# A change to a kernel

A Trainium2 kernel in Tile. Each change is traced through the code before it is run; then its result is given, and at the end why.

## The inputs

From the reference program:

~~~python
D_MODEL = 2048
BATCH = 1
SEQ = 512
DEPTH = 1
DEC_BATCH = 1
DEC_SEQ = 64
PAST_LEN = 128
CHUNK = 64
N_META = 16
Q_BLOCK = 128
EPS = 1e-6
N_DIFF_HEADS = 8
DIFF_HEAD_DIM = 64
DIFF_V_DIM = 2 * DIFF_HEAD_DIM
D_DIFF_QK = N_DIFF_HEADS * 2 * DIFF_HEAD_DIM
D_DIFF = N_DIFF_HEADS * DIFF_V_DIM
DIFF_SCALE = DIFF_HEAD_DIM ** -0.5
N_MLA_HEADS = 8
MLA_NOPE_DIM = 128
MLA_ROPE_DIM = 64
MLA_V_DIM = 128
MLA_Q_LORA = 512
MLA_KV_LORA = 256
D_MLA = N_MLA_HEADS * MLA_V_DIM
MLA_SCALE = (MLA_NOPE_DIM + MLA_ROPE_DIM) ** -0.5
ROPE_THETA = 10000.0
D_MIX = D_DIFF + D_MLA
D_IN = 2 * D_DIFF_QK + D_DIFF + MLA_Q_LORA + MLA_KV_LORA + MLA_ROPE_DIM
OFF_K = D_DIFF_QK
OFF_V = 2 * D_DIFF_QK
OFF_CQ = OFF_V + D_DIFF
OFF_CKV = OFF_CQ + MLA_Q_LORA
OFF_KR = OFF_CKV + MLA_KV_LORA
REL_BUCKETS = 32
REL_MAX_DIST = 128
D_FF = ((8 * D_MODEL // 3 + 255) // 256) * 256
kernel_name = 'hymba_diff_mla_streaming_encoder_step'
~~~

The reference program's inputs, by name, type and shape:

~~~text
x_prompt: float32 [1, 512, 2048]
x_sample: float32 [1, 64, 2048]
cache_diff_k: float32 [1, 1, 128, 8, 2, 64]
cache_diff_v: float32 [1, 1, 128, 8, 128]
cache_mla_ckv: float32 [1, 1, 128, 256]
cache_mla_krope: float32 [1, 1, 128, 64]
meta_tokens: float32 [16, 2048]
rel_bias: float32 [32, 8]
norm_attn_g: float32 [1, 2048]
w_in: float32 [1, 2048, 3904]
diff_lambda: float32 [1, 4, 64]
diff_subln_g: float32 [1, 128]
mla_q_norm_g: float32 [1, 512]
mla_w_uq: float32 [1, 512, 1536]
mla_kv_norm_g: float32 [1, 256]
mla_w_ukv: float32 [1, 256, 2048]
w_out: float32 [1, 2048, 2048]
norm_ffn_g: float32 [1, 2048]
ffn_w_gate: float32 [1, 2048, 5632]
ffn_w_up: float32 [1, 2048, 5632]
ffn_w_down: float32 [1, 5632, 2048]
final_norm_g: float32 [2048]
~~~

## The kernel

This version passes the check below. Parts that the changes do not touch are left out, as marked.

~~~python
import itertools
import math
from contextlib import ExitStack
import numpy as np
import concourse.bass as bass
import concourse.tile as tile
from concourse import mybir
from concourse._compat import with_exitstack
F32 = mybir.dt.float32
F32R = mybir.dt.float32r
AF = mybir.ActivationFunctionType
ALU = mybir.AluOpType
AX = mybir.AxisListType
PSUM = bass.MemoryType.PSUM
DRAM = bass.MemoryType.DRAM
P = 128
D = 2048
KC = D // P
SEQ, NM, NS, PAST = 512, 16, 64, 128
OWN = NS + NM
TQ = SEQ + NS
T = NM + TQ
TH = T // 2
TP = T + PAST
QH = TQ // 2
# ... lines 26 to 30 left out
FC = FF // P
# ... lines 32 to 43 left out
        self.slots = {}
    def bank(self, name, bufs):
        self.slots[name] = [0.0] * bufs
# ... lines 47 to 54 left out
    def spawn(self, rank, gen, after=()):
# ... lines 56 to 79 left out
    def matmul(self, out, lhsT, rhs, start, stop):
        n = int(np.prod(rhs.shape[1:]))
        self.streams.now += max(n, 256) * (0.00042 if rhs.dtype == F32R else 0.00168)
        self.tc.keep_in_program_order(self.pe.matmul(out, lhsT, rhs, start=start, stop=stop))
# ... lines 84 to 103 left out
):
    nc = tc.nc
    V, S, Q, G = Engine(tc, nc.vector), Engine(tc, nc.scalar), Engine(tc, nc.sync), nc.gpsimd
    st = Streams()
    PE = OrderedTensorEngine(tc, st)
# ... lines 109 to 112 left out
    def load(dst, src):
        Q.dma_start(dst, src)
# ... lines 115 to 120 left out
        V.tensor_tensor(lo, src, f32(hi), op=ALU.subtract)
    def split(hi, lo, src):
        S.activation(hi, src, AF.Copy)
        sub_lo(lo, src, hi)
    def split_scaled(hi, lo, src, g):
        S.activation(hi, src, AF.Copy, scale=g)
        V.scalar_tensor_tensor(lo, src, g, f32(hi), op0=ALU.mult, op1=ALU.subtract)
    def rsqrt(r, v):
        S.activation(r, v, AF.Ln)
        S.activation(r, r, AF.Exp, scale=-0.5)
        V.tensor_tensor(v, v, r, op=ALU.mult)
        V.scalar_tensor_tensor(v, v, -0.5, r, op0=ALU.mult, op1=ALU.mult)
        V.scalar_tensor_tensor(r, v, 1.5, r, op0=ALU.add, op1=ALU.mult)
# ... lines 134 to 137 left out
        wh = pool.tile([P, kcs, cols], F32R, name="wh", tag="wh", bufs=WH_BUFS)
        wl = pool.tile([P, kcs, cols], F32R, name="wl", tag="wl", bufs=WH_BUFS)
# ... lines 140 to 164 left out
            w = wp.tile([P, 8, P], F32R, name="wh", tag="wh", bufs=WH_BUFS)
# ... lines 166 to 172 left out
    def probabilities_times_values(pt_b, p5, vkeys, vpast, pool, tbanks, pso, pace, done, own_bank=True):
        def evac(name, src, rows, cols):
            hi = pool.tile([P, cols], F32R, name=name + "h", tag="pkh", bufs=3)
# ... lines 176 to 188 left out
        last = []
        for g, blocks in enumerate((((0, 0), (0, 1), (0, 2), (0, 3)), ((1, 0), (1, 1), (1, 2), (1, 3)),
# ... lines 191 to 209 left out
            if g < 2:
                last = [(g, pair, 0)]
            elif g == 2:
                last = [(2, cut(pair, P, 0, 384), P), (4, cut(pair, NM, 384, 512), 384)]
            else:
                last = [(3, cut(pair, P, 0, 256), 256)]
# ... lines 216 to 236 left out
    def scores(b, sp, passes, bank=0):
# ... lines 238 to 242 left out
        pieces = [(bank, W, k0)] if flat else [(0, W // 2, 0), (1, W // 2, W // 2)]
        for at, w, k0 in pieces:
# ... lines 245 to 290 left out
    with ExitStack() as ph:
# ... lines 292 to 323 left out
        with tc.tile_pool(name="xn", bufs=1) as xn, tc.tile_pool(name="xc", bufs=1, side="right") as xc:
# ... lines 325 to 340 left out
            junk = xn.tile([P, 512], F32, name="junk")
            xt_in = {}
            def load_x(cg, c0=0, c1=512, other=()):
                cs = slice(cg * 512 + c0, cg * 512 + c1)
# ... lines 345 to 357 left out
            def transpose_x(kc):
                cg, k = kc // 4, kc % 4
                if kc in (0, 2):
                    room = sbig("pxt").rearrange("p a b -> p (a b)")
                    parts = [(room[:, 0:T], slice(0, T))]
                    outs = [room[:, o:o + n] for o, n in tok]
                else:
                    main, rest = tbank("pxa"), pso.tile([P, 512], F32, name="pxb", tag="po")
                    parts = [(main, slice(0, SEQ)), (rest[:, 0:OWN], slice(SEQ, T))]
# ... lines 367 to 389 left out
            def piece(store_, i, p, names, dtype):
                tiles = []
                for name in names:
                    if i:
                        tiles.append(xn.tile([P, 4, P], dtype, name=name, tag=f"{name}{i}", bufs=2))
# ... lines 395 to 578 left out
        def values(h, z, vh, vl):
# ... lines 580 to 584 left out
            def keep(na, nb):
                split(vh[:, 0:4, :], vl[:, 0:4, :], na)
                split(vh[0:OWN, 4, :], vl[0:OWN, 4, :], nb)
            yield from natural(z, nv_p[:, c], nv_s[:, c], keep)
            yield 1.5
        def diff_attend(h, khs, kl, vh, vl):
            bias = ap.tile([P, 528], F32, name="bias")
            load(bias, skewed(h, 127, P, 528))
            G.memset(bias[0:64, 464:528], -BIG)
            bias5 = ap.tile([NS, P + NS], F32, name="bias5")
            load(bias5[:, 0:NS], skewed(h, 527, NS, NS))
            load(bias5[:, NS:NS + P], skewed(h, 399, NS, P))
            yield 3.0
            for b in range(5):
# ... lines 599 to 601 left out
                for c in range(2):
# ... lines 603 to 605 left out
                    asked.append(scores(b, sp, list(zip(qs[h % 2][c], (khs[c], kl))), c))
                    if flat and not c:
                        continue
                    for c in range(2) if flat else (c,):
# ... lines 610 to 613 left out
                        V.tensor_tensor_reduce(
                            out=vw(e[0:n, 0:W]), in0=view, in1=vw(bt), op0=ALU.add, op1=ALU.min,
                            scale=-1.0, scalar=3e38, accum_out=nm[0:n])
                        S.activation(e[0:n, 0:W], e[0:n, 0:W], AF.Exp, bias=nm[0:n], scale=-1.0,
                                     accum_out=ls[0:n, c:c + 1])
                        es.append(e)
# ... lines 620 to 629 left out
            scored[h]["done"] = True
# ... lines 631 to 637 left out
            S.activation(sq, o32, AF.Square)
# ... lines 639 to 641 left out
            for i in range(2):
                PE.matmul(pq[:, i, 0:QH], ones, sq[:, i * QH:(i + 1) * QH], start=True, stop=True)
            V.tensor_scalar(hv(sq, TQ), ev(pq, QH), 1.0 / P, EPS, op0=ALU.mult, op1=ALU.add)
# ... lines 645 to 649 left out
            else:
                yield [released[h]]
                mix_rooms(h)
                split(mixh[h], mixl[h], o32)
            st.give("sp", 1.7)
            yield 2.0
        def key_latent_norm():
            pq = yield from sum_squares("sp", zs[4:6], ztile)
            v = ztile("v")
            V.tensor_scalar(hv(v), ev(pq), 1.0 / KVL, EPS, op0=ALU.mult, op1=ALU.add)
# ... lines 660 to 665 left out
            for j in range(5):
# ... lines 667 to 669 left out
                for i in range(2):
                    PE.transpose(pn[0:n, i * P:(i + 1) * P], zs[4 + i][:, o:o + n], ident)
# ... lines 672 to 682 left out
        scored = [dict(done=False) for _ in range(H)]
        def latent_tile(i):
# ... lines 685 to 692 left out
            if i == 6:
                t = ztile()
                S.activation(hv(t[both[0], :]), ev(ps[both[1]]), AF.Copy)
                V.tensor_tensor(hv(t[both[0], :]), hv(t[both[0], :]), ev(ps[both[0]]), op=ALU.add)
                for r in both:
                    V.tensor_tensor(zs[i][r, :], t[both[0], :], rb[both[0], :], op=ALU.mult)
            elif i > 3:
                V.tensor_tensor(hv(zs[i]), ev(ps), hv(rb), op=ALU.mult)
                if i == 5:
                    key_norm.append(st.spawn(2, key_latent_norm()))
# ... lines 703 to 705 left out
        def projections():
# ... lines 707 to 752 left out
            for g in range(4):
# ... lines 754 to 757 left out
                for k in range(4):
                    kc = 4 * g + k
                    for j in range(2):
                        c = slice(j * P, (j + 1) * P)
                        mm3([ps[j][:, 0, 0:QH], ps[j][:, 1, 0:QH]], wh[:, k, c], wl[:, k, c],
                            halves(xsq[kc][0]), halves(xsq[kc][1]), kc == 0, kc == KC - 1)
# ... lines 764 to 771 left out
            normed.append(st.spawn(0, query_norm()))
            st.spawn(20, heads())
            mixing.append(st.spawn(30, mix_out(first_out)))
# ... lines 775 to 781 left out
        def query_latent(i, z):
            cqh[i], cql[i] = (zl.tile([P, TQ], F32R, name=f"cq{w}{i}", tag=f"q{i // 2}{i % 2}{t}")
                              for w, t in zip("hl", "sz"))
            if i == 0:
                sqs[0] = values_room("vl", "sqs", F32).rearrange("p a b -> p (a b)")[:, 0:TQ]
                S.activation(sqs[0], z, AF.Square)
            else:
                sq = ztile("sq")[:, 0:TQ] if i == 3 else ap.tile([P, TQ], F32, name="sq")
                S.activation(sq, z, AF.Square)
                G.tensor_tensor(sqs[0], sqs[0], sq, op=ALU.add)
            split_scaled(cqh[i], cql[i], z, gq[:, i:i + 1])
        mixh, mixl = [None] * H, [None] * H
        released = [dict(done=False) for _ in range(KC)]
# ... lines 795 to 797 left out
        def release(kc):
            released[kc]["done"] = True
            if kc < H - 1:
                assert att[kc]["done"]
                mix_rooms(kc)
                load(f32(mixl[kc]), mspill[kc])
                S.activation(mixh[kc], f32(mixl[kc]), AF.Copy)
                V.tensor_tensor(mixl[kc], f32(mixl[kc]), f32(mixh[kc]), op=ALU.subtract)
            elif kc == 8:
                for name, w, src in (("cos", "h", c_cos), ("sin", "l", c_sin)):
                    at_x[name] = x_room(kc, w, name, F32)
                    load(at_x[name], src)
# ... lines 810 to 813 left out
            elif kc in (12, 13):
                i = kc - 12
                oth = slice(64 - i * 64, 128 - i * 64)
                rq.append([x_room(kc, "hl"[j], f"rq{i}{'sm'[j]}")[:, 0:TQ] for j in range(2)])
                load(f32(rq[i][1][oth, :]), qmask[oth, :])
        def query_norm():
            yield 6.0
            v = ztile("v")[:, 0:TQ]
            for i in range(2):
                c = slice(i * QH, (i + 1) * QH)
                yield from st.take("tp")
                pq = tbank("pq")
                PE.matmul(pq[:, 0:QH], ones, sqs[0][:, c], start=True, stop=True)
                V.tensor_scalar(v[:, c], pq[:, 0:QH], 1.0 / QL, EPS, op0=ALU.mult, op1=ALU.add)
# ... lines 828 to 831 left out
        def rope(dst, z):
            n = z.shape[1]
            c = slice(T - n, T)
# ... lines 835 to 840 left out
            V.tensor_tensor(dst, dst, t, op=ALU.add)
        sign = az.tile([P, 1], F32, name="sign")
        load(sign, c_rot)
        rk, ch, cl, rq = [], [], [], []
        def latent_keys():
# ... lines 846 to 848 left out
            ch.extend([keys_room("kh0", "ch0"), keys_room("kh1", "ch1")])
            cl.extend([keys_room("kl", "cl0"), values_room("vh", "cl1").rearrange("p a b -> p (a b)")[:, 0:TP]])
            rk.extend([rkh, rkl])
            cache = ap.tile([P, 4, P], F32, name="cache", tag="na")
            load(cache[:, 0:2, :], cache_ckv.rearrange("p (a c) -> p a c", a=2))
            for r in both:
                load(cache[:, 2, r], cache_kr)
            for i in range(2):
                oth = slice(64 - i * 64, 128 - i * 64)
                load(f32(rkl[i][oth, :]), kmask[oth, :])
            for i in range(2):
                split(ch[i][:, 0:T], cl[i][:, 0:T], zs[4 + i])
# ... lines 861 to 863 left out
            for i in range(3):
                PE.transpose(pk[:, i * P:(i + 1) * P], cache[:, i, :], ident)
            for i in range(2):
                split(ch[i][:, T:TP], cl[i][:, T:TP], pk[:, i * P:(i + 1) * P])
# ... lines 868 to 882 left out
            for j, (o, n) in enumerate(tok):
                PE.transpose(pn[0:n, j * DH:(j + 1) * DH], kr[both[0], o:o + n], ident[0:DH, 0:DH])
# ... lines 885 to 892 left out
            keyed.update(done=True)
        keyed = dict(done=False)
        named = dict(done=False)
        aq, probs = [], []
        def latent_room():
# ... lines 898 to 900 left out
            aq.append(ph.enter_context(tc.tile_pool(name="aq", bufs=1, side="right", reuse_waits="tile")))
            for i in range(2):
# ... lines 903 to 907 left out
                probs.append((pb, p5))
            for i, tag in enumerate(("vl", "vh", "vl")):
                km_rooms.append(values_room(tag, f"km{i}").rearrange("p a b -> p (a b)")[:, 0:TP])
            km_rooms.append(aq[0].tile([P, TP], F32R, name="km3"))
            kw.append(aq[0].tile([P, 4, P], F32R, name="kw"))
            named["done"] = True
        km_rooms, kw = [], []
        def mix_out(first_out):
            for i in range(KC):
                if i == KC - HELD:
# ... lines 918 to 932 left out
                load(x, xspill[i])
                V.tensor_tensor(hv(x, TQ), hv(x, TQ), ev(ps, QH), op=ALU.add)
                store(x1spill[i], x)
                st.give(bank, 1.5)
        prepared = dict(done=False)
# ... lines 938 to 953 left out
        turns = itertools.cycle(((9, "l"), (11, "h")))
        def weights4(src, shape, whole=True):
            n = int(np.prod(shape[1:]))
            def tile_at(k, w, dtype):
                t = x_room(k, w, "mw", dtype)[:, 0:n]
                if len(shape) == 3:
                    return t.rearrange("p (k c) -> p k c", k=shape[1])
                return t.rearrange("p (k a c) -> p k a c", k=shape[1], a=shape[2])
            wr = tile_at(*next(turns), F32)
            for k in range(shape[1]):
                load(wr[:, k], src[:, k])
            wh, wl = (tile_at(10, w, F32R) for w in "hl") if whole else (kw[0][:, 0:2, :], kw[0][:, 2:4, :])
            split(wh, wl, wr)
# ... lines 967 to 980 left out
        def pair_values(j):
# ... lines 982 to 984 left out
            for i, (o, n) in enumerate(tok + [(T, PAST)]):
# ... lines 986 to 990 left out
                split(vh[0:n, i, :], vl[0:n, i, :], pv[0:n, 0:256])
                st.give("tp", 1.6)
                yield 0.5
            valued[j].update(done=True, v=(vh, vl))
        def queries_keys(h):
# ... lines 996 to 998 left out
            split(qnh, qnl, z)
# ... lines 1000 to 1010 left out
            split(kv3(kmh), kv3(kml), ps[:, :, 0:TPH])
            st.give("ps", 2.5)
            return (qnh, qnl), (kmh, kml)
        def latent_attend(h, qn, km):
# ... lines 1015 to 1017 left out
            for b in range(5):
# ... lines 1019 to 1025 left out
                V.tensor_reduce(nm[0:n], view, axis=AX.XY if len(view.shape) == 3 else AX.X, op=ALU.max, negate=True)
                S.activation(vw(e[0:n, 0:W]), view, AF.Exp, bias=nm[0:n], scale=1.0, accum_out=ls[0:n])
# ... lines 1028 to 1032 left out
            asked[h]["done"] = True
# ... lines 1034 to 1036 left out
            c = slice(i * P, (i + 1) * P)
            if h < H - 1:
                o32 = x_room(9, "h", "o32", F32)[:, 0:TQ]
                done = lambda po, lo_, hi_: S.activation(o32[:, lo_:hi_], po, AF.Copy)
            else:
                done = lambda po, lo_, hi_: split(lath[h][:, lo_:hi_], latl[h][:, lo_:hi_], po)
            tbanks = [("tp", tbank)] + [("sp", lambda: sbig("tp2")[:, 0, :])] * (h == H - 1)
            yield from probabilities_times_values(
                pb, p5, [(vh[:, t, c], vl[:, t, c]) for t in range(5)],
                (vh[:, 5, c], vl[:, 5, c]), aq[0], tbanks, pso, 1.0 * (h == H - 1), done, own_bank=h < H - 1)
# ... lines 1047 to 1051 left out
        def out_weights(n, wr, wh, wl):
            split(wh, wl, wr)
# ... lines 1054 to 1057 left out
        def fetch(n):
            if n < 2 * KC:
# ... lines 1060 to 1064 left out
        parts_in = [dict(done=False) for _ in range(4 + H)]
        def first_outputs():
            yield [parts_in[4]]
            for j in range(2):
                yield from st.take("ps")
                ps = pjt()
                early.append([ps[:, i, 0:QH] for i in range(2)])
# ... lines 1072 to 1076 left out
        def tail():
# ... lines 1078 to 1083 left out
            rows = [rw.tile([P, TQ], F32R, name="rows", tag="rows", bufs=2) for _ in range(2)]
# ... lines 1085 to 1091 left out
            def room(tag):
                return ma.tile([P, 4, P], F32R, name=tag, tag=tag, bufs=2)
            def four(t):
                return t[:, 0:4 * P].rearrange("p (k c) -> p k c", k=4)
            rooms = [[four(t) for t in rows], [room("wh"), room("wl")], [room("wh"), room("wl")],
                     [four(ma.tile([P, TQ], F32R, name="xg", tag="xg", bufs=2)) for _ in range(2)]]
# ... lines 1098 to 1105 left out
            for part in ("w0", 0, "w2", 1, 2, 3, "w1", "w3", 4, 5, 6):
# ... lines 1107 to 1117 left out
                e["done"] = True
        lat = [None] * H
        asked = [dict(done=False) for _ in range(H)]
        valued = [dict(done=False) for _ in range(H // 2)]
        def heads():
# ... lines 1123 to 1140 left out
            prepared["done"] = True
# ... lines 1142 to 1145 left out
        S.ordered = V.ordered = False
    PE = nc.tensor
    bc, close_bc = pool("bc", "right")
# ... lines 1149 to 1152 left out
    CHAIN = ((1, "a"), (5, "b"), (6, "a"), (2, "c"), (7, "a"), (3, "b"), (4, "a"))
    WIDE = ((1, "a"), (2, "c"), (4, "d"), (5, "b"), (6, "a"), (3, "b"), (7, "a"))
# ... lines 1155 to 1158 left out
    def operand_tile(m, p):
        b = bc.tile([P, 2, QH], F32R, name=f"b{p}_{m}")
        operands[m, p] = (b[:, 0, :], b[:, 1, :])
        return b
    def operand(m, p, src):
        operand_tile(m, p)
        hi, lo = operands[m, p]
        pin(S.activation(hi, src, AF.Copy))
        pin(V.tensor_tensor(lo, src, f32(hi), op=ALU.subtract))
# ... lines 1168 to 1178 left out
            yield
    def load_raw(pool, src, r0, nk, c0, bufs, tag="raw"):
        r = pool.tile([P, nk, 256], F32, name="raw", tag=tag, bufs=bufs)
        load(r, src[r0:r0 + nk * P, c0:c0 + 256].rearrange("(k p) c -> p k c", p=P))
        return r
    pm_cm = tc.tile_pool(name="pm4", bufs=4, space=PSUM, reuse_waits="tile")
    pm = pm_cm.__enter__()
# ... lines 1186 to 1191 stand in the diff
            if n == 8:
                return both
# ... lines 1194 to 1206 stand in the diff
        for i in range(max(len(xs), len(ys))):
            m = min(x[i].shape[1] for x in (xs, ys) if len(x) > i)
            pick = lambda z: z[i] if len(z) > i and z[i].shape[1] == m else z[0][:, k:k + m, :]
            engine.tensor_tensor(w[:, k:k + m, :], pick(xs), pick(ys), op=op)
            k += m
        return w
    def quadrants(raws):
        vs = [r.rearrange("p (m t) (f c) -> p t f m c", t=2, f=2) for r in raws]
        return sum(v.shape[3] for v in vs), [[v[:, t, f] for v in vs] for f in range(2) for t in range(2)]
    def winograd(wpool, spool, raws, slots, take, banks=None, engine=V, step=lambda: None, stag=("ws", 3),
                 chain=(), ready=None, made=None, plan=None):
        first, last = not banks, take is not None
        banks = {} if banks is None else banks
# ... lines 1220 to 1222 left out
        def lhs(p):
            if p in ready:
                return ready[p]
            if p in (1, 2, 4):
                return split_weights(wpool, n, {1: a11, 2: a12, 4: a22}[p])
            if p not in made:
                made[p] = {
                    5: lambda: subtotal(spool, stag, n, G, ALU.add, a21, a22),
# ... lines 1231 to 1233 left out
            return split_weights(wpool, n, [made[p]])
        shared = {}
        for i, (p, name) in enumerate(chain or [(p, p) for p in ORDER]):
            new = name not in shared
            if first:
                shared[name] = banks[p] = shared[name] if not new else pmt()[:, 0:QH]
            wh, wl = lhs(p)
# ... lines 1241 to 1251 stand in the diff
            if plan:
                plan(i, lhs)
            step()
    for m in range(8):
        for p in ORDER:
            bc.tile([P, 2, QH], F32, name=f"b{p}_{m}")
    def last_room(p):
        return bc.tile([P, 2, QH], F32, name=f"b{p}_7")
    last_rooms = {p: last_room(p) for p in ORDER[:6]}
    making = iter(())
    def output_half(i, ps, hf, n):
        mix_times(i, ps, range(4 * hf, 4 * hf + 4))
        ws.pop(2 * i + hf)
        fetch(n)
        for _ in range(2):
            next(making, None)
    def square(i, x):
        S.activation(sq2 if i == 0 else rb2, x, AF.Square)
        if i:
            G.tensor_tensor(sq2, sq2, rb2, op=ALU.add)
    for i in range(KC):
        x = ma.tile([P, TQ], F32, name="x", tag="x", bufs=3)
        load(x, x1spill[i])
# ... lines 1275 to 1278 left out
        elif i < KC - 2:
            ps = [pmt()[:, 0:QH] for _ in range(2)]
            for hf in range(2):
                output_half(i, ps, hf, 2 * i + hf + 2 if (i, hf) != (KC - 3, 1) else 2 * KC - 2)
        elif i == KC - 2:
            last = [[pmt()[:, 0:QH] for _ in range(2)] for _ in range(2)]
            for hf, j in itertools.product(range(2), range(2)):
                output_half(i + j, last[j], hf, 2 * KC - 3 + 2 * j if not hf else 2 * KC)
            close_mx()
            fw, close_fw = pool("fw", "right")
            fr, close_fr = pool("fr", "right")
            V.ordered = S.ordered = True
            n, (a11, a12, a21, a22) = quadrants([raw0])
            made = {5: subtotal(ma, ("wr", WR_BUFS), n, G, ALU.add, a21, a22)}
            ready = {p: split_weights(fw, n, a) for p, a in ((1, a11), (2, a12))}
            ps = last[0]
        else:
            ready.update({p: split_weights(fw, n, a) for p, a in ((4, a22), (5, [made[5]]))})
            made[6] = subtotal(ma, ("wr", WR_BUFS), n, V, ALU.subtract, [made[5]], a11)
            ps = last[1]
        for xi, pi in zip(halves(x), ps):
            V.tensor_tensor(xi, xi, pi, op=ALU.add)
        if i == KC - 1:
# ... lines 1302 to 1308 left out
        S.activation(xg, x, AF.Copy, scale=gF[:, i:i + 1])
        if i % 2:
            if m < 7:
                sums = [last_rooms[p][:, m % 2, :] for p in (5, 6, 4, 3)]
            else:
                sums = [ma.tile([P, QH], F32, name="bs", tag="bs", bufs=4) for _ in range(4)]
            making = token_operands(m, xe, xg, *sums)
            next(making)
        if i < KC - 1:
# ... lines 1318 to 1320 left out
        if i == 2:
            raw0 = load_raw(rw, w_gate, 0, 8, 0, 1)
# ... lines 1323 to 1326 left out
    banks0 = {}
    raw1 = load_raw(fr, w_gate, 1024, 8, 0, 2)
    ready1 = {}
    def first_plan(i, lhs):
        if i in (1, 3):
            ready.update({p: lhs(p) for p in ((6, 3), (7,))[i // 2]})
            next(making)
# ... lines 1334 to 1336 left out
    winograd(fw, ma, [raw0], range(4), None, banks0, stag=("wr", WR_BUFS), ready=ready, made=made, plan=first_plan)
    for _ in making:
        pass
    square(KC - 1, x)
    V.ordered = S.ordered = False
# ... lines 1342 to 1344 left out
    def combined(c11, c12, c21, c22, chain):
        s = {}
        copied = {1: c11, 5: c22, 6: c12, 4: c21}
        added = {2: (c11,), 7: (c22,) if chain is CHAIN else (c22, c21), 3: (c12,)}
        def take_sums(p, banks):
            if p in copied:
                S.activation(copied[p], banks[p], AF.Copy)
            else:
                for c in added[p]:
                    V.tensor_tensor(c, c, banks[p], op=ALU.add)
        if chain:
            return take_sums
        def take(p, banks):
            if p == 1:
                room = fb.tile([P, 2, QH], F32, name="s", tag="parts", bufs=2)
                s.update({1: room[:, 0, :], 2: room[:, 1, :]})
                S.activation(s[1], banks[1], AF.Copy)
            elif p == 6:
                V.tensor_tensor(s[2], s[1], banks[6], op=ALU.add)
                V.tensor_tensor(c12, s[2], banks[5], op=ALU.add)
            elif p == 3:
                V.tensor_tensor(c12, c12, banks[3], op=ALU.add)
            elif p == 7:
                V.tensor_tensor(s[2], s[2], banks[7], op=ALU.add)
                V.tensor_tensor(c22, s[2], banks[5], op=ALU.add)
                V.tensor_tensor(c21, s[2], banks[4], op=ALU.add)
            elif p == 2:
                V.tensor_tensor(c11, s[1], banks[2], op=ALU.add)
        return take
    PIECE = {1: 0, 2: 2, 3: 3, 5: 4, 6: 5, 4: 6, 7: 7}
# ... lines 1375 to 1388 stand in the diff
        pin(V.tensor_tensor(lo, f32(lo), f32(hi), op=ALU.subtract))
    def fetch_whole(m, p, src):
        operand_tile(m % 8, p)
        load(f32(operands[m % 8, p][1]), src)
    def act_quarter(m, q):
        return actspill[2 * m + q // 2, :, q % 2 * QH:(q % 2 + 1) * QH]
    def starter():
# ... lines 1396 to 1398 left out
        todo = [p for p, _ in CHAIN]
        for i in range(len(todo) + 2):
            if i < len(todo):
                for m in range(blocks[0]):
                    if m < WHOLE:
                        fetch_whole(m, todo[i], whole(m, todo[i]))
                    else:
                        fetch_parts(m, todo[i])
# ... lines 1407 to 1411 left out
    def builder(m0, count):
        for m in range(m0, m0 + count):
            for pair in ((1, 2), (4, 5)):
                acts.append([bc.tile([P, 2, QH], F32R, name=f"b{p}_{m % 8}").rearrange("p a b -> p (a b)")
                             for p in pair])
                load(f32(acts[-1][1]), actspill[len(acts) - 1 + 2 * m0])
        for hi, lo in acts:
            for _ in range(5):
                yield
            pin(S.activation(hi, f32(lo), AF.Copy))
            pin(V.tensor_tensor(lo, f32(lo), f32(hi), op=ALU.subtract))
    def token_norm():
        for i in range(2):
            pq = pmt()
            PE.matmul(pq[:, 0:QH], ones, sq2[:, i * QH:(i + 1) * QH], start=True, stop=True)
            V.tensor_scalar(sq2[:, i * QH:(i + 1) * QH], pq[:, 0:QH], 1.0 / D, EPS, op0=ALU.mult, op1=ALU.add)
        rsqrt(rb2, sq2)
        yield
    def gated(g, engine=G):
        for f in range(2):
# ... lines 1432 to 1438 stand in the diff
            b = fb.tile([P, 2, QH], F32R, name="parts", tag="parts", bufs=2)
            S.activation(b[:, 0, 0:1], (yield), AF.Copy)
            S.activation(b[:, 0, :], srcs[PIECE[p]], AF.Copy)
            V.tensor_tensor(b[:, 1, :], srcs[PIECE[p]], f32(b[:, 0, :]), op=ALU.subtract)
            store(partspill[u, :, PIECE[p]], f32(b))
# ... lines 1444 to 1450 stand in the diff
            r = fb.tile([P, 2, TQ], F32, name="raw", tag=tag, bufs=2)
            r = r.rearrange("p a b -> p (a b)")[:, 0:n * 256].rearrange("p (k c) -> p k c", k=n)
            load(r, w_down[m0 * 256 + i * n * P:m0 * 256 + (i + 1) * n * P, d * 256:(d + 1) * 256].rearrange(
                "(k p) c -> p k c", p=P))
            fetched[m0, d].append(r)
    y, columns = {}, {}
    def accumulator(i, tile):
        y[i], columns[i] = halves(tile), tile
        load(tile, x2spill[i])
# ... lines 1460 to 1462 left out
    pieces = None
    for u in range(FC // 2):
        out = {}
        for which, wsrc in (("g", w_gate), ("u", w_up)):
            first = turn == 0
            raws = []
            for hf in range(2):
                if turn == 1:
                    raws.append(raw1)
                elif turn:
                    rp, bufs = (rw, 1) if turn % 3 == 0 else (fr, 2)
                    raws.append(load_raw(rp, wsrc, hf * 1024, 8, u * 256, bufs))
                turn += 1
            c = fb.tile([P, 2, TQ], F32, name="c", tag="c" + which, bufs=2)
            chain = () if first else CHAIN if u == FC // 2 - 1 and which == "u" else WIDE
            take = combined(*quarters(c[:, 0, :], c[:, 1, :]), chain)
            ending = u == FC // 2 - 1 and which == "u"
# ... lines 1480 to 1486 stand in the diff
                def take(p, banks):
                    combine(p, banks)
                    if p in (2, 7, 3, 4):
                        q = {2: 0, 3: 1, 4: 2, 7: 3}[p]
                        G.tensor_tensor(w[q], w[q], g[q], op=ALU.mult)
            done = [0]
            c11, c12, c21, c22 = quarters(c[:, 0, :], c[:, 1, :])
            took = {1: c11, 5: c22, 6: c12, 4: c21, 2: c11, 7: c22, 3: c12}
            def step():
                nonlocal pieces, sum5
                if u == 0 and which == "u":
                    next(norm, None)
# ... lines 1499 to 1509 stand in the diff
                    if done[0] == 2:
                        accumulator(1, rw.tile([P, TQ], F32, name="y1", tag="rows", bufs=2))
            if first:
                winograd(fw, fs, raws, range(4, 8), take, banks0, step=step, ready=ready1)
            else:
                winograd(fw, fs, raws, range(8), take, step=step, chain=chain)
            out[which] = c
# ... lines 1517 to 1521 left out
        assert pieces is None
        if u == FC // 2 - 1:
            break
        for f in range(2):
            G.tensor_tensor(w[:, f, :], w[:, f, :], g[:, f, :], op=ALU.mult)
            if u < WHOLE or FC // 2 - blocks[-1] <= u < FC // 2 - 1:
                store(actspill[2 * u + f], w[:, f, :])
        if u < FC // 2 - blocks[-1]:
            b11, b12, b21, b22 = quarters(w[:, 0, :], w[:, 1, :])
            t = g.rearrange("p f (h c) -> p (f h) c", h=2)
            G.tensor_tensor(t[:, 0, :], b12, b11, op=ALU.subtract)
            G.tensor_tensor(t[:, 1, :], b22, t[:, 0, :], op=ALU.subtract)
            G.tensor_tensor(t[:, 2, :], b21, t[:, 1, :], op=ALU.subtract)
            G.tensor_tensor(t[:, 3, :], b22, b12, op=ALU.subtract)
            if u < WHOLE:
                store(sumspill[u], t)
# ... lines 1538 to 1545 stand in the diff
    fetch_raw(0, blocks[0], 2)
    for f in range(2):
        store(actspill[FC - 2 + f], out["u"][:, f, :])
    kept, turned = {}, {}
    groups = [(o, min(P, TQ - o)) for o in range(0, TQ, P)]
    def plain_weights(m0, n, d):
        r = load_raw(fr, w_down, m0 * 256, 2 * n, d * 256, 2)
        kept[d] = []
        for i in range(n):
            w = [room(names, F32R)[:, 0:512].rearrange("p (k c) -> p k c", k=2) for _ in range(2)]
            split(*w, r[:, 2 * i:2 * i + 2, :])
# ... lines 1557 to 1561 left out
    def turn(q):
        rooms = [columns[i] for i in range(4 * q - 4, 4 * q) if i in columns]
        rooms += [room(names) for _ in range(5 - len(rooms))]
        for g, t in enumerate(rooms):
            o, n = groups[g]
            ps = pmt()
            for k in range(4):
                PE.transpose(ps[0:n, k * P:(k + 1) * P], column(4 * q + k, o, n), ident)
            turned[g, q] = t[0:n, 0:512]
            S.activation(turned[g, q], ps[0:n, :], AF.Copy)
            yield
    def token_rows(g, d):
        o, n = groups[g]
        if d % 2 == 0:
            banks0[g] = pmt()
        out = banks0[g][0:n, d % 2 * 256:d % 2 * 256 + 256]
        for k, (hi, lo) in enumerate(acts):
# ... lines 1579 to 1599 stand in the diff
                cs = slice(q * 512, (q + 1) * 512)
                store(y_prompt[o:o + n, cs] if g < 4 else y_sample[:, cs], z)
    def down_rows(m0, n, d, slots, step):
        raws = fetched.pop((m0, d))
        y11, y12, y21, y22 = *y[2 * d], *y[2 * d + 1]
        parts = {1: (y11,), 5: (y22,), 6: (y12,), 2: (y11,), 7: (y22,), 3: (y12,), 4: (y21,)}
        def take(p, banks):
            for c in parts[p]:
                V.tensor_tensor(c, c, banks[p], op=ALU.add)
        winograd(fw, fs, raws, slots, take, step=step, chain=CHAIN, made={5: sum5} if (m0, d) == (0, 0) else None)
    def room(names, dtype=F32):
        return bc.tile([P, 2, QH], dtype, name=next(names)).rearrange("p a b -> p (a b)")
    pinned[0] = True
    first = 0
    for bi, n in enumerate(blocks):
        slots = [(first + k) % 8 for k in range(n)]
        if bi + 1 < len(blocks):
# ... lines 1617 to 1638 stand in the diff
                    load(y5[1], x2spill[5, :, QH:TQ])
                    fetch_raw(first, n, 3)
                elif bi == 0 and d == 2:
                    Q.ordered = False
                    close_fb()
                    yy, close_yy = pool("yy")
                    y5[0] = yy.tile([P, 384], F32, name="y5")
                    y[5] = [y5[0][:, 0:QH], y5[1]]
                    load(y[5][0], x2spill[5, :, 0:QH])
                if bi == 0 and 2 < d < KC // 2 - 1:
                    fetch_raw(first, n, d + 1)
                if bi == 0 and d > 1:
                    for i in range(2 * d + 2, min(2 * d + 4, KC)):
                        accumulator(i, yy.tile([P, TQ], F32, name=f"y{i}"))
# ... lines 1653 to 1659 stand in the diff
            pin(S.preload_act_table_set("natural_log_exp_and_others"))
            turning = turn(3)
            for d in range(KC // 2):
                plain_weights(first, n, d)
# ... lines 1664 to 1678 stand in the diff
        first += n
    close_yy()
    close_fs()
    close_fr()
    close_fw()
    close_rw()
    close_bc()
# ... lines 1686 to 1724 left out
def kernel(**inputs):
# ... lines 1726 to 1729 left out
    def add(name, a):
        arrays[name] = a
        args.append(nc.dram_tensor(name, a.shape, mybir.dt.from_np(a.dtype), kind="ExternalInput").ap())
    for name, shape in _INS.items():
        add(f"in_{name}", np.ascontiguousarray(inputs[name]).reshape(shape))
    for name, a in zip(_CONSTS, shape_constants()):
        add(f"c_{name}", a)
    for i, (shape, _) in enumerate(_OUTS):
        args.append(nc.dram_tensor(f"out_{i}", shape, F32, kind="ExternalOutput").ap())
# ... lines 1739 to 1741 left out
    return tuple(np.asarray(r.results[0][f"out_{i}"]).reshape(full) for i, (_, full) in enumerate(_OUTS))
~~~

## The check

Each version is built for the chip and then run in the instruction-level simulator with its race detector on. The run must end, and the outputs must be finite and agree with the reference within bounds. A version can fail by a data race, a semaphore race, a deadlock, NaN or inf, wrong values, a read of memory that it has not written, or a refusal by the build. The simulator fills memory that was never written with NaN and refuses most reads of bytes that still belong to an earlier tile. Tile gives a tile its slot at its first write; tiles of one tag take their slots in the order in which the code first writes them, while other ready work may be reordered; a deadlock over slots is found when the kernel is built.

## Change 1, to the kernel above

~~~diff
--- before.py
+++ after.py
@@ -1186,6 +1186,7 @@
     def pmt():
         return pm.tile([P, 512], F32, name="m", tag="m")
     spare = []
+    fifths = []
     def weight_tiles(wpool, n):
         if n == 8 or not spare:
             both = [wpool.tile([P, 8, P], F32R, name=x, tag=x, bufs=2) for x in ("wh", "wl")]
@@ -1194,13 +1195,24 @@
             spare.append([w[:, 4:8, :] for w in both])
             return [w[:, 0:4, :] for w in both]
         return spare.pop()
+    def fifth_tiles():
+        if not fifths:
+            r = room(fifth_weights, F32R)[:, 0:4 * P].rearrange("p (k c) -> p k c", k=4)
+            fifths.extend([[r[:, 2 * i:2 * i + 1, :], r[:, 2 * i + 1:2 * i + 2, :]] for i in range(2)])
+        return fifths.pop()
     def split_weights(wpool, n, srcs):
+        if n == 5:
+            srcs = srcs if len(srcs) == 2 else [srcs[0][:, 0:4, :], srcs[0][:, 4:5, :]]
+            parts = [weight_tiles(wpool, 4), fifth_tiles()]
+            for (wh, wl), s in zip(parts, srcs):
+                split(wh, wl, s)
+            return [[x[i][:, k, :] for x in parts for k in range(x[i].shape[1])] for i in range(2)]
         wh, wl = weight_tiles(wpool, n)
         k = 0
         for s in srcs:
             split(wh[:, k:k + s.shape[1], :], wl[:, k:k + s.shape[1], :], s)
             k += s.shape[1]
-        return wh, wl
+        return [[w[:, k, :] for k in range(n)] for w in (wh, wl)]
     def subtotal(spool, stag, n, engine, op, xs, ys):
         w = spool.tile([P, n, P], F32, name="ws", tag=stag[0], bufs=stag[1])
         k = 0
@@ -1241,11 +1253,11 @@
             for k in range(n):
                 hi, lo = operands[slots[k], p]
                 for x in (hi, lo):
-                    PE.matmul(banks[p], wh[:, k, :], x, start=first and new and k == 0 and x is hi, stop=False,
+                    PE.matmul(banks[p], wh[k], x, start=first and new and k == 0 and x is hi, stop=False,
                               skip_group_check=not new)
             for k in range(n):
                 hi, lo = operands[slots[k], p]
-                PE.matmul(banks[p], wl[:, k, :], hi, start=False, stop=last and k == n - 1,
+                PE.matmul(banks[p], wl[k], hi, start=False, stop=last and k == n - 1,
                           skip_group_check=not new)
             if last:
                 take(p, banks)
@@ -1375,14 +1387,15 @@
     def fetch_parts(m, p):
         load(f32(operand_tile(m % 8, p)), partspill[m, :, PIECE[p]])
     def fetcher(m0, count):
-        n = 0
         for m in range(m0, m0 + count):
             for p in ORDER:
                 fetch_parts(m, p)
                 yield
-                n += 1
-                if n % 2 == 0:
-                    yield
+                yield
+    def late_parts(m):
+        for p, _ in CHAIN:
+            fetch_parts(m, p)
+            yield
     def split_in_place(m, p):
         hi, lo = operands[m, p]
         pin(S.activation(hi, f32(lo), AF.Copy))
@@ -1432,7 +1445,7 @@
             V.tensor_tensor(g[:, f, :], g[:, f, :], rb2, op=ALU.mult)
             S.activation(g[:, f, :], g[:, f, :], AF.Silu)
             engine.tensor_tensor(g[:, f, :], g[:, f, :], rb2, op=ALU.mult)
-    blocks = [4, 4, 4, 4, 4, 2]
+    blocks = [4, 4, 4, 4, 5, 1]
     WHOLE = 2
     def parts(u, srcs):
         for p in ORDER:
@@ -1444,7 +1457,11 @@
         yield
     fetched = {}
     def fetch_raw(m0, n, d):
-        fetched[m0, d] = [load_raw(fr, w_down, m0 * 256, 2 * n, d * 256, 2)]
+        fetched[m0, d] = [load_raw(fr, w_down, m0 * 256, 2 * min(n, 4), d * 256, 2)]
+        if n == 5:
+            r = room(fifth_raws)[:, 0:512].rearrange("p (k c) -> p k c", k=2)
+            load(r, w_down[(m0 + 4) * 256:(m0 + 5) * 256, d * 256:(d + 1) * 256].rearrange("(k p) c -> p k c", p=P))
+            fetched[m0, d].append(r)
     def fetch_raw_in_halves(m0, n, d):
         fetched[m0, d] = []
         for i, tag in enumerate(("cg", "cu")):
@@ -1480,7 +1497,6 @@
             if ending:
                 Q.ordered = True
                 fetch_raw(0, blocks[0], 0)
-                fetch_raw_in_halves(0, blocks[0], 1)
                 accumulator(0, rw.tile([P, TQ], F32, name="y0", tag="rows", bufs=2))
                 combine, w, g = take, quarters(c[:, 0, :], c[:, 1, :]), out["g"]
                 g = quarters(g[:, 0, :], g[:, 1, :])
@@ -1499,11 +1515,13 @@
                 done[0] += 1
                 if pieces and (which == "u" or done[0] > 4):
                     try:
-                        pieces.send(took[WIDE[done[0] - 1][0]][:, 0:1])
+                        pieces.send(took[(chain or WIDE)[done[0] - 1][0]][:, 0:1])
                     except StopIteration:
                         pieces = None
                 if ending:
                     next(start)
+                    if done[0] == 5:
+                        fetch_raw_in_halves(0, blocks[0], 1)
                     if done[0] == 6:
                         n, (_, _, a21, a22) = quadrants(fetched[0, 0])
                         sum5 = subtotal(fs, ("ws", 3), n, G, ALU.add, a21, a22)
@@ -1538,8 +1556,6 @@
             else:
                 pieces = parts(u, [b11, b12, b21, b22] + [t[:, i, :] for i in range(4)])
                 next(pieces)
-    for _ in start:
-        pass
     y234 = rw.tile([P, 8 * 256], F32, name="y234", tag="raw", bufs=1)
     for i in range(2, 4):
         accumulator(i, y234[:, (i - 2) * TQ:(i - 1) * TQ])
@@ -1579,21 +1595,23 @@
             wh, wl = kept[d][k]
             for i, (a, b) in enumerate(((hi, wh), (hi, wl), (lo, wh))):
                 PE.matmul(out, a[:, o:o + n], b, start=k + i == 0, stop=k == len(acts) - 1 and i == 2)
-        if d % 2:
-            q = d // 2
-            z = turned[g, q]
-            V.tensor_tensor(z, z, banks0[g][0:n, :], op=ALU.add)
-            S.activation(junk[0:n], z, AF.Square, accum_out=small[0:n, 4 * g + q:4 * g + q + 1])
-            if g == 4 and q < 2:
+        q, fine = d // 2, g == 4 and d > 5
+        if d % 2 or fine:
+            cs = slice(d % 2 * 256, d % 2 * 256 + 256) if fine else slice(0, 512)
+            at = 8 * g + q + (d == 7 and fine)
+            z = turned[g, q][:, cs]
+            V.tensor_tensor(z, z, banks0[g][0:n, cs], op=ALU.add)
+            S.activation(junk[0:n, cs], z, AF.Square, accum_out=small[0:n, at:at + 1])
+            if q < 2:
                 G.tensor_tensor(z, z, gain[q][0:n], op=ALU.mult)
         if d == KC // 2 - 1:
-            v, r = small[0:n, 32 + g:33 + g], small[0:n, 40 + g:41 + g]
-            V.tensor_reduce(v, small[0:n, 4 * g:4 * g + 4], axis=AX.X, op=ALU.add)
+            v, r = small[0:n, 48 + g:49 + g], small[0:n, 56 + g:57 + g]
+            V.tensor_reduce(v, small[0:n, 8 * g:8 * g + 4 + fine], axis=AX.X, op=ALU.add)
             V.tensor_scalar(v, v, 1.0 / D, EPS, op0=ALU.mult, op1=ALU.add)
             rsqrt(r, v)
             for q in range(4):
                 z = turned[g, q]
-                if g == 4 and q < 2:
+                if q < 2:
                     S.activation(z, z, AF.Copy, scale=r)
                 else:
                     V.scalar_tensor_tensor(z, z, r, gain[q][0:n], op0=ALU.mult, op1=ALU.mult)
@@ -1617,22 +1635,27 @@
             if bi + 2 == len(blocks):
                 build = builder(first + n, blocks[bi + 1])
             else:
-                build = fetcher(first + n, blocks[bi + 1])
+                build = fetcher(first + n, 4)
             def step():
+                next(start, None)
                 next(build, None)
                 next(turning, None)
-            turning = iter(())
+                next(late, None)
+            turning, late = iter(()), iter(())
             if bi + 2 == len(blocks):
                 rest = [m for m in range(8) if m not in slots]
                 free = [f"b{p}_{m}" for m in rest[::-1][:2] for p in ORDER]
                 free += [f"b{p}_{m}" for m in rest[:-2] for p in (3, 6, 7)]
                 free += [f"b{p}_{m}" for m in slots for p in ORDER]
                 names = iter(free)
+                fifth_raws, fifth_weights = (itertools.cycle([next(names) for _ in range(2)]) for _ in range(2))
             for d in range(KC // 2):
                 if bi + 2 == len(blocks) and d in (3, 5, 7):
                     turning = turn((d - 3) // 2)
                 if bi + 2 == len(blocks) and d == 4:
                     S.activation(y5[0][:, QH:384], y5[1][:, 0:384 - QH], AF.Copy)
+                if bi + 3 == len(blocks) and d == KC // 2 - 1:
+                    late = late_parts(first + n + 4)
                 if bi == 0 and d == 1:
                     accumulator(4, y234[:, 2 * TQ:3 * TQ])
                     y5 = [None, y234[:, 3 * TQ:3 * TQ + QH]]
@@ -1653,7 +1676,7 @@
                 if (first, d) not in fetched:
                     fetch_raw(first, n, d)
                 down_rows(first, n, d, slots, step)
-            for g in (build, turning):
+            for g in (build, turning, late):
                 for _ in g:
                     pass
         else:
@@ -1664,15 +1687,15 @@
                 if d == 0:
                     small = room(names)
                     junk = room(names)[:, 0:512]
+                if d == 0:
+                    gain = [room(names)[:, 0:512] for _ in range(4)]
+                    for q in range(4):
+                        load(gain[q], g_fin[q * 512:(q + 1) * 512].unsqueeze(0).to_broadcast([P, 512]))
                 for g in range(2):
                     token_rows(g, d)
                 if d == 1:
                     for _ in turning:
                         pass
-                if d == 5:
-                    gain = [room(names)[:, 0:512] for _ in range(4)]
-                    for q in range(4):
-                        load(gain[q], g_fin[q * 512:(q + 1) * 512].unsqueeze(0).to_broadcast([P, 512]))
             for g in range(2, 5):
                 for d in range(KC // 2):
                     token_rows(g, d)
~~~

### Trace

**Step 1. Hunks in order.**
- `fifths = []` is a new list.
- `fifth_tiles` uses `bc` rooms named by `fifth_weights`. `split_weights` gets an `n == 5` branch and returns lists of `[P,128]` views.
- The `winograd` matmuls read `wh[k]`, `wl[k]`.
- `fetcher` yields twice per part. `late_parts(m)` is new.
- `blocks` becomes `[4,4,4,4,5,1]`.
- `fetch_raw` caps the main load at 4 and puts the fifth block in a `fifth_raws` room.
- `fetch_raw_in_halves` moves to `done[0] == 5`. `pieces.send` indexes by `chain or WIDE`.
- The draining `for _ in start` goes away. `step` now calls `next(start, None)` and `next(late, None)`.
- `token_rows` has new `small` columns, a `fine` case and a wider `q < 2` case. The `gain` loads move to `d == 0`.

**Step 2. Block arithmetic.** FF is 5632, so FC is 44 and FC//2 is 22, and 4+4+4+4+5+1 = 22. The `first` values are 0, 4, 8, 12, 16, 21. Block 4 uses slots 0..4 and the last block is m = 21. The spill test `21 <= u < 21` is now empty. The builder with m0 = 21, count = 1 loads `actspill[len(acts) - 1 + 42]`, that is 42 and 43. Both are written after the loop by `store(actspill[FC - 2 + f], ...)`. The builder's source is therefore written.

**Step 3. u = 20 now makes parts.** Do the pieces end before `assert pieces is None` at u = 21? The loop has seven parts and a trailing `yield`, so it needs eight sends. In "g", done 5, 6, 7 give three; in "u", done 1..5 give five. The eighth raises StopIteration at done = 5. CHAIN's p values 1,5,6,2,7 are all keys of `took`, and each `take` has written that quarter before `step()`. The assertion holds. The shape of `partspill` is declared in left-out lines, so index 20 cannot be checked there.

**Step 4. The halves' slots.** Tags "cg" and "cu" have two slots, held by u = 20 and u = 21. The u = 20 tiles are read by the pieces until part seven, at done = 4 of "u". The new tiles are first written at done = 5, after `pieces.send` in the same step. All readers of the old tiles therefore precede them, and no slot wait points forward. That matters under `Q.ordered = True`: with the call in its old place the load would have stood before those stores. `sum5` at done = 6 reads `fetched[0, 0]`, which is loaded earlier.

**Step 5. The undrained starter.** It has 7 + 2 = 9 trips. The ending steps take seven, and trips 7 and 8 now run after products 0 and 1 of block 0, d = 0. Their body is partly left out. No fetch belongs to them, since `i < len(todo)` is false, so what remains concerns `todo` entries up to the last two, p = 3 and p = 4. If they are splits delayed by two trips, those products stand at positions 5 and 6 of CHAIN, later than trips 7 and 8. Both operands are then ready in trace order.

**Step 6. Fetching m = 16..20.** In block 3, slots are 4..7 and `fetcher(16, 4)` fills slots 0..3. It makes 28 parts at two yields, 56 steps, against 8 × 7 = 56 available. The first fetch comes at step 1, the last at step 55. Could `late_parts(20)` rebind `operands[4, p]` while m = 12 still needs it? It starts only at d = 7. Product 0 reads p = 1, then `step()` fetches p = 1; product 3 reads p = 2, then p = 2 is fetched; product 6 reads p = 4, then p = 4. The name changes only after the last reader of each, and the new tile waits for the old release. `fetch_parts` brings both hi and lo, so no split is missing.

**Step 7. Five-block weights.** `quadrants` sees shapes m = 4 and m = 1, so n = 5. For a subtotal of `[made]` (5) and `[4,1]`: trip 0 has m = 4 and picks `z[0][:, 0:4, :]`; trip 1 has m = 1 and picks `z[0][:, 4:5, :]` against the fifth. Two made inputs give m = 5 at once. `split_weights` cuts 0:4 and 4:5, and the result has 4 + 1 = 5 views for k = 0..4. A `[P,5,P]` "ws" tile is smaller than the n = 8 tile of that tag.

The fifth room is 576 wide and 512 are used, as four 128-column parts. `pop()` hands out pair 1, then pair 0. The third room reuses the first name at product 4 and needs only products 0 and 1 finished, the same rhythm as the two halves of each of two "wh" slots. No cycle forms.

**Step 8. Names.** With slots 0..4, `rest` is [5,6,7]. The list holds 14 + 3 + 35 = 52 names. The builder holds b1, b2, b4, b5 of slot 5, and the list takes only 3, 6, 7 of it. The four fifth names are in slot 7, whose operands (m = 15) end with block 3. They are drawn before the d loop, so before `fetch_raw(16, 5, 0)`. Turn rooms draw roughly nine, weights 16, and small, junk and gain six: about 35 with the fifths. Names do not run out. `gain` at d = 0 may fall on slot 0 tiles of block 4, whose reads are all traced earlier, so the load waits for them.

**Step 9. `token_rows`.** Normal case: `at = 8g+q`, and the reduce is over 8g..8g+3. For g = 4: q = 0,1,2 write 32..34, d = 6 writes 35, d = 7 writes 36, and the reduce takes five, 32..36. Sums use 48..52 and 56..60, clear of those. At d = 6 the bank half 0:256 is read, then d = 7's `start` clears bits of the whole bank. The Trainium skill's page on PSUM says the bits are cleared, not data, and the first half is already complete. PE against V on one bank is a dependence Tile draws. In the wider `q < 2` case, GpSimd touches only SBUF z and gain; Square reads z before the gain multiply, and the final pass scales by r only. `gain` is now loaded before the first use at d = 1.

**Step 10. Return type.** Visible users of `split_weights` are `ready` entries, reached through `lhs`, and the matmuls, which index by k. Other users, if any, stand in left-out lines.

**Step 11. Weighing.** No printed line gives a fault. The riskiest access is the reload of slot 4 with m = 20 while block 3 runs. It is closed by `for p, _ in CHAIN` in `late_parts`, advanced by `step()` after the matmuls of that same p. What is left is the unseen extent of `partspill` and the starter's tail. The forecast is a pass.

Verdict before the run: it passes the check (chance of passing: 79 in 100).

### Result

The version passed the check. It also gave the right result on a Trainium2 chip.

## Why change 1 passed

A near version deadlocked:

~~~text
DeadlockException: Deadlock detected!
Tile b4_5_22225 (needed by I-22226, InstDMACopy from kernel.py::93) is waiting for a slot of tag 'b4_5' (without tag= or offset=, a tile's tag is its name) of pool 'bc' (bufs=1); all of that tag's slots are held by b4_5_10381.
Tile b6_5_22305 (needed by I-22306, InstDMACopy from kernel.py::93) is waiting for a slot of tag 'b6_5' (without tag= or offset=, a tile's tag is its name) of pool 'bc' (bufs=1); all of that tag's slots are held by b6_5_10378.
[cut]
~~~

From that version to this one:

~~~diff
--- before.py
+++ after.py
@@ -1498,5 +1498,4 @@
                 Q.ordered = True
                 fetch_raw(0, blocks[0], 0)
-                fetch_raw_in_halves(0, blocks[0], 1)
                 accumulator(0, rw.tile([P, TQ], F32, name="y0", tag="rows", bufs=2))
                 combine, w, g = take, quarters(c[:, 0, :], c[:, 1, :]), out["g"]
@@ -1522,4 +1521,6 @@
                 if ending:
                     next(start)
+                    if done[0] == 5:
+                        fetch_raw_in_halves(0, blocks[0], 1)
                     if done[0] == 6:
                         n, (_, _, a21, a22) = quadrants(fetched[0, 0])
~~~

The easiest place to break is the third user of tags "cg" and "cu", `bufs=2` each, which `fetch_raw_in_halves` takes while u = 20's pieces are still being stored.

The code decides: `Q.ordered = True` keeps the loads and stores on the sync queue in program order, and a slot passes on only after the old tile's last reader.

In the near version the two loads were issued at the start of the ending pass. The "cg" load needs the slot of u = 20's `g`, of which `t` is a view. Four of u = 20's seven parts remain to be copied, and `store(partspill[u, :, PIECE[p]], f32(b))` for them stands behind that load; with "parts" at `bufs=2`, the copies need those stores. On "cu", the raw half was written before u = 21's `c`, so `c` had to wait for u = 20's `w`. Yet each remaining piece first reads `took[...][:, 0:1]`, a slice of that `c`. Either is a cycle.

Here `if done[0] == 5:` stands after `pieces.send`. Three sends in "g" and four in "u" finish the seven parts, and `c` is already written.

The printed part of the message names only b4_5 and b6_5 DMA copies waiting on held slots; these are likely later loads stuck behind the cycle. The cg or cu pair is not in the part shown, which is cut.

The trace in hindsight. The forecast was right. Step 4 decided it: readers of u = 20's tiles precede the new loads, and the old place put the load before the stores under `Q.ordered = True`. It did not state the second cycle, in which u = 21's `c` in "cu" would follow the raw half. Recounted: 7 parts, eighth send at done = 5; 56 fetcher steps; 52 names against 35 draws; sums in columns 32 to 36. Steps 3 and 5 left the extent of `partspill` and the starter's body to omitted lines, and step 10 other users of `split_weights`; the pass settles that none of these breaks the check. The chip's right result is reported as well.

To carry over. When a load into a reused tag stands on an ordered queue, count the pending stores that free its old tile and check that they come before it. Check too that it does not take the slot ahead of a tile those stores' producers must read.
